# A change to a kernel

A Trainium2 kernel in Tile. Each change is traced through the code before it is run; then its result is given, and at the end why.

## The inputs

From the reference program:

~~~python
D_MODEL = 1024
BATCH = 1
SEQ = 1024
DEPTH = 2
GRID_W = 64
CTX_LEN = 256
N_MIXERS = 2
EPS = 1e-6
RET_HEADS = 4
RET_DK = 256
RET_DV = 512
RET_QK = RET_HEADS * RET_DK
RET_V = RET_HEADS * RET_DV
RET_IN = 2 * RET_QK + 2 * RET_V
RET_CHUNK = 128
ROPE_BASE = 10000.0
LRU_WIDTH = 1280
LRU_BLOCKS = 10
LRU_BW = LRU_WIDTH // LRU_BLOCKS
CONV_W = 4
LRU_C = 8.0
N_RET = (DEPTH + 1) // 2
N_LRU = DEPTH // 2
kernel_name = "hybrid_retention_rglru_prefix_dit"
_drawn_inputs = setup_inputs
def setup_inputs(seed: int = 0) -> dict:
    key = jax.random.key(seed)
    ks = jax.random.split(key, 24)
    f32 = jnp.float32
    nrm = lambda k, shape, s: jax.random.normal(k, shape, f32) * s
    x = nrm(ks[0], (BATCH, SEQ, D_MODEL), 1.0)
    c = nrm(ks[1], (BATCH, D_MODEL), 1.0)
    ctx = nrm(ks[2], (BATCH, CTX_LEN, D_MODEL), 1.0)
    c_ctx = nrm(ks[3], (D_MODEL,), 1.0)
    mod_w = nrm(ks[4], (DEPTH, D_MODEL, 3 * D_MODEL), D_MODEL ** -0.5)
    mod_b = nrm(ks[5], (DEPTH, 3 * D_MODEL), 0.02)
    norm_pre = 1.0 + nrm(ks[6], (DEPTH, D_MODEL), 0.02)
    norm_post = 1.0 + nrm(ks[7], (DEPTH, D_MODEL), 0.02)
    ret_w_in = nrm(ks[8], (N_RET, D_MODEL, RET_IN), D_MODEL ** -0.5)
    base = jnp.log1p(-(2.0 ** (-5.0 - jnp.arange(RET_HEADS, dtype=f32))))
    ret_log_decay = base * (1.0 + nrm(ks[9], (N_RET, 2, RET_HEADS), 0.1))
    ret_gn = 1.0 + nrm(ks[10], (N_RET, RET_V), 0.02)
    ret_w_out = nrm(ks[11], (N_RET, RET_V, D_MODEL), RET_V ** -0.5)
    lru_w_in = nrm(ks[12], (N_LRU, D_MODEL, 2 * LRU_WIDTH), D_MODEL ** -0.5)
    lru_conv_w = nrm(ks[13], (N_LRU, CONV_W, LRU_WIDTH), CONV_W ** -0.5)
    lru_conv_b = nrm(ks[14], (N_LRU, LRU_WIDTH), 0.01)
    lru_w_a = nrm(ks[15], (N_LRU, 2, LRU_BLOCKS, LRU_BW, LRU_BW), LRU_BW ** -0.5)
    lru_b_a = nrm(ks[16], (N_LRU, 2, LRU_WIDTH), 0.01)
    lru_w_x = nrm(ks[17], (N_LRU, 2, LRU_BLOCKS, LRU_BW, LRU_BW), LRU_BW ** -0.5)
    lru_b_x = nrm(ks[18], (N_LRU, 2, LRU_WIDTH), 0.01)
    a_pow_c = jax.random.uniform(ks[19], (N_LRU, 2, LRU_WIDTH), f32, 0.9, 0.999)
    a_base = a_pow_c ** (1.0 / LRU_C)
    lru_lambda = jnp.log(a_base) - jnp.log1p(-a_base)
    lru_w_out = nrm(ks[20], (N_LRU, LRU_WIDTH, D_MODEL), LRU_WIDTH ** -0.5)
    return {"x": x, "c": c, "ctx": ctx, "c_ctx": c_ctx,
            "mod_w": mod_w, "mod_b": mod_b, "norm_pre": norm_pre, "norm_post": norm_post,
            "ret_w_in": ret_w_in, "ret_log_decay": ret_log_decay, "ret_gn": ret_gn, "ret_w_out": ret_w_out,
            "lru_w_in": lru_w_in, "lru_conv_w": lru_conv_w, "lru_conv_b": lru_conv_b,
            "lru_w_a": lru_w_a, "lru_b_a": lru_b_a, "lru_w_x": lru_w_x, "lru_b_x": lru_b_x,
            "lru_lambda": lru_lambda, "lru_w_out": lru_w_out}
def setup_inputs(seed=0):
    import zlib
    import numpy as np
    out = dict(_drawn_inputs(seed))
    spreads = {}
    factors = {'norm_pre': 2.705,
     'norm_post': 4.145,
     'ret_gn': 15.896,
     'lru_conv_b': 5.751,
     'lru_b_a': 64.0,
     'lru_b_x': 46.96}
    for name, (base, spread) in spreads.items():
        noise = np.random.default_rng([zlib.crc32(name.encode()), seed]).standard_normal(out[name].shape)
        drawn = base * np.exp(spread * noise) if base else spread * noise
        out[name] = __import__('jax').numpy.asarray(drawn.astype(out[name].dtype))
    for name, factor in factors.items():
        out[name] = (out[name] * factor).astype(out[name].dtype)
    return out
~~~

## The kernel

This version passes the check below. Parts that the changes do not touch are left out, as marked.

~~~python
from contextlib import ExitStack
import numpy as np
import concourse.bass as bass
import concourse.tile as tile
from concourse import mybir
from concourse._compat import with_exitstack
F = mybir.dt.float32
R = mybir.dt.float32r
BF = mybir.dt.bfloat16
AF = mybir.ActivationFunctionType
ALU = mybir.AluOpType
PSUM = bass.MemoryType.PSUM
DRAM = bass.MemoryType.DRAM
P = 128
D = 1024
KT = D // P
SEQ = 1024
CTX = 256
NTOK = SEQ + CTX
H = 4
DK = 256
DV = 512
# ... lines 23 to 25 left out
GAP = 4
XW = SEQ + GAP + CTX
# ... lines 28 to 48 left out
def hybrid_kernel(ctx: ExitStack, tc: tile.TileContext, x, cx, cst, rope, par, rows, ldec,
                  mod0, modw, wru, wro, wlx, wlg, wgt, wlo, out):
    nc = tc.nc
    V, A, G, T, S = nc.vector, nc.scalar, nc.gpsimd, nc.tensor, nc.sync
# ... lines 53 to 60 left out
    bigp = pool("big")
    def big(shape, dt, name):
        return bigp.tile(shape, dt, tag="big", name=name, bufs=NBIG)
# ... lines 64 to 86 left out
    def rms_rstd(ss):
        V.tensor_scalar(ss, ss, 1.0 / D, EPS, ALU.mult, ALU.add)
        A.activation(ss, ss, AF.Sqrt)
        V.reciprocal(ss, ss)
    GN = (512, 512, 256)
    class Tokens:
# ... lines 93 to 95 left out
        def alloc(self, g, ctx_tile=big):
            for i in range(2):
                if g == 2:
                    self.t[g, i] = ctx_tile([P, KT, C], R, f"{self.name}c{i}")
                else:
                    for a in range(2):
                        self.t[g, a, i] = big([P, 4, 512], R, f"{self.name}{g}{a}{i}")
# ... lines 103 to 111 left out
    def w1_load(h, u, raw=None, pair=None):
        if raw is None:
            raw = wp.tile([P, D], F, tag="raw", name="raw", bufs=2)
# ... lines 115 to 121 left out
        raw, wh, wl = (t[:, lo:hi] for t in w)
# ... lines 123 to 137 left out
    cs = epa.tile([P, 2, SEQ], F, name="cs")
# ... lines 139 to 142 left out
    def pbank(name, bufs=6):
# ... lines 144 to 152 left out
    def squares(xts, junk, ss, js):
        for j in js:
            A.activation(junk(), xts[j], AF.Square, accum_out=ss[:, j:j + 1])
    def norm_x(xts, ss):
        rms_rstd(ss[:, 0:len(xts)])
        for j, xt in enumerate(xts):
            if j == 3:
                A.activation(xt, xt, AF.Copy, scale=ss[:, j:j + 1])
            else:
                V.tensor_scalar(xt, xt, ss[:, j:j + 1], None, ALU.mult)
# ... lines 163 to 165 left out
    def modulate(src, dst, g, k, on_y, on_l):
# ... lines 167 to 172 left out
        else:
            V.tensor_scalar(dst, src, gain, shift, ALU.mult, ALU.add)
# ... lines 175 to 191 left out
    def mod_mul(acc, mw):
        for kt in range(KT):
# ... lines 194 to 196 left out
            else:
                V.scalar_tensor_tensor(o, mw[:, kt, :], a, o, ALU.mult, ALU.add)
        V.tensor_tensor(acc[:, 0, :], acc[:, 0, :], acc[:, 1, :], ALU.add)
# ... lines 200 to 203 left out
    V.scalar_tensor_tensor(npg, prm[:, V_SC:V_SC + KT], 1.0, prm[:, V_NP:V_NP + KT], ALU.add, ALU.mult)
# ... lines 205 to 208 left out
    xT = [big([P, 4, 512], F, f"xT{a}") for a in range(2)]
    raws = [big([P, 2, D], F, f"raws{a}") for a in range(2)]
# ... lines 211 to 290 left out
    for k in range(2, KT):
# ... lines 292 to 294 left out
        if k == 5:
            xts = load_x(1, sp_x)
            w6 = w1_load(0, 9, None, big([P, 2, D], R, "un9"))
# ... lines 298 to 320 left out
    start_order.close()
# ... lines 322 to 346 left out
    with ExitStack() as st:
        ep = None
        def mod_vec(layer, kind, vecs):
            accs = [ep.tile([P, D], F, tag=f"acc{w}", name="acc") for w in vecs]
            for k in range(KT):
                mw = ep.tile([P, D], F, tag="mwl", name="mwl", bufs=2)
                S.dma_start(mw, modw[layer, k * P:(k + 1) * P, kind * D:(kind + 1) * D])
                for w, acc in zip(vecs, accs):
                    if k == 0:
                        V.tensor_scalar(acc, mw, act[:, k, w:w + 1], None, ALU.mult)
                    else:
                        V.scalar_tensor_tensor(acc, mw, act[:, k, w:w + 1], acc, ALU.mult, ALU.add)
            return accs
        def mod_sum(layer, kind, vecs, accs):
            for w, acc in zip(vecs, accs):
                if kind == 2:
                    dst = ep.tile([P, D], F, tag="mwl", name="dst", bufs=2)
                    S.dma_start(dst, rows[2 + layer:3 + layer, :].rearrange("o d -> (o d)").partition_broadcast(P))
                    for n in range(2):
                        ps = psa.tile([P, 512], F, tag="md", name="ps_m")
                        T.matmul(ps, ones, acc[:, n * 512:(n + 1) * 512], start=True, stop=True)
                        V.tensor_tensor(dst[:, n * 512:(n + 1) * 512], ps, dst[:, n * 512:(n + 1) * 512], ALU.add)
# ... lines 369 to 371 left out
                else:
                    dst = gm(layer, w, 1 - kind)
                    bias = (V_SC if kind else V_SH) + layer * KT
                    for a in range(2):
# ... lines 376 to 379 left out
                        V.tensor_tensor(dst[:, 4 * a:4 * a + 4], ps.rearrange("p (b c) -> p b c", c=P)[:, :, 0],
                                        prm[:, bias + 4 * a:bias + 4 * a + 4], ALU.add)
                    if kind == 1:
                        V.scalar_tensor_tensor(dst, dst, 1.0, prm[:, V_NP + layer * KT:V_NP + (layer + 1) * KT],
                                               ALU.add, ALU.mult)
        def decays():
# ... lines 386 to 392 left out
            for h in range(H):
# ... lines 394 to 396 left out
                V.scalar_tensor_tensor(m, ct[:, 0], lf, m, ALU.mult, ALU.add)
                A.activation(m, m, AF.Exp)
                G.tensor_tensor(m, m, ct[:, 2], ALU.add)
# ... lines 400 to 404 left out
        def rates():
# ... lines 406 to 410 left out
            V.tensor_scalar(s, e, 2.0, None, ALU.add)
# ... lines 412 to 414 left out
            V.tensor_scalar(r, z, 1.0 / 19, 1.0 / 17, ALU.mult, ALU.add)
            for n in (15, 13, 11, 9, 7, 5, 3, 1):
                V.tensor_tensor(r, r, z, ALU.mult)
                V.tensor_scalar(r, r, 1.0 / n, None, ALU.add)
            V.tensor_tensor(r, r, s, ALU.mult)
            V.tensor_scalar(s, lam, -1.0, 0.0, ALU.mult, ALU.max)
            V.scalar_tensor_tensor(r, r, 2.0, s, ALU.mult, ALU.add)
# ... lines 422 to 433 left out
        def finish_kq(h, g, kq, pse):
# ... lines 435 to 448 left out
            G.tensor_tensor(o2[:, 1], r[1, 0], r[0, 1], ALU.add)
# ... lines 450 to 497 left out
        st0.close()
# ... lines 499 to 534 left out
    epa_st.close()
# ... lines 536 to 538 left out
    ra = pool("retA", p2, side="right")
    def big2(shape, dt, name):
        return b2p.tile(shape, dt, tag="big2", name=name, bufs=2)
    def raw2(name, src):
        raw = ra.tile([P, 2, C], F, tag="raw2", name=name, bufs=3)
        S.dma_start(raw, src)
        return raw
    def raw4(name):
        return ra.tile([P, D], F, tag="raw4", name=name, bufs=2)
    def raw_v(h, c):
        raw = raw4("vraw").rearrange("p (a b) -> p a b", a=2)
        S.dma_start(raw, dv[h][c])
        return raw
    def load_v(h, c, raw=None):
        raw = raw_v(h, c) if raw is None else raw
        vh = ra.tile([P, 2, DV], R, tag="vh", name="vh", bufs=2)
        vl = ra.tile([P, 2, DV], R, tag="vl", name="vl", bufs=2)
# ... lines 556 to 564 left out
    def load_q(h, c, raw=None):
        return split_qk(ra, raw2("qraw", dq[h][c]) if raw is None else raw, "q", 2)
    def load_kd(h, d, c, raw=None):
        if raw is None:
            raw = raw2("ktraw", dkt[h][c])
        kd = (ra if d else rc).tile([P, 2, 2, DK], R, tag="kd", name="kd")
        kh, kl = kd[:, 0], kd[:, 1]
# ... lines 572 to 577 left out
    def state_half(bank, h, d, st_, e, kk, vv):
# ... lines 579 to 586 left out
        else:
            V.scalar_tensor_tensor(st_["t"][:, e, :], st_["t"][:, e, :], cd[:, h, d:d + 1], ps, ALU.mult, ALU.add)
# ... lines 589 to 619 left out
    def back_step(bank, h, i):
        c = BC[i]
        if c:
            qq = bq.pop((h, i))
            for qt in range(2):
                ps = q_state(bank, qq, spB[h], qt)
                o = ra.tile([P, DV], F, tag="opart", name="opart", bufs=8)
# ... lines 627 to 634 left out
    def gate_pieces():
        for u in range(4):
            w = w1_unit(3, 8 + u)
            for g in range(3):
                g_piece(ra, 3, u, g, w, "raw2", 3)
                yield
    rc = None
    class Step:
        pass
    def fwd_load(h, c, raws=(None, None)):
        s = Step()
        s.h, s.c = h, c
        raw = raw2("kraw", dk[h][c]) if raws[0] is None else raws[0]
        if (h, c) == (0, 0):
            kk = ra.tile([P, 2, 2, C], R, tag="kd", name="kT")
        else:
            kk = rc.tile([P, 2, 2, C], R, name="kT")
        A.activation(kk[:, 0], raw, AF.Copy)
        split_l(G, kk[:, 1], raw, kk[:, 0])
        s.kT = kk[:, 0], kk[:, 1]
        s.q = load_q(h, c, raws[1])
        if raws[0] is None:
            s.v = load_v(h, c)
        return s
    back_load(0, 0)
    pieces = gate_pieces()
    for i, n in enumerate((3, 3, 3, 3)):
        if i == 3:
            cur = fwd_load(0, 0)
        for _ in range(n):
            next(pieces)
        back_step(pbank, 0, i)
        back_load(0, i + 1)
    psa_st.close()
    p1.close()
    p2l = ExitStack()
    rd = pool("retD", p2, side="right")
    rc = pool("retC", p2l)
    p2s = ExitStack()
    pa_st = ExitStack()
    psa2 = pool("ps_a", pa_st, PSUM)
    psm = pool("ps_m", p2s, PSUM)
    psy = pool("ps_y", p2s, PSUM)
    def bank_m(name):
        return psm.tile([P, 512], F, tag="m", name=name, bufs=4)
    def bank_a(name):
        return psa2.tile([P, 512], F, tag="a", name=name, bufs=2)
    def bank_y(name):
        return psy.tile([P, 512], F, tag="y", name=name, bufs=2)
    yac, wo = {}, {}
    h2 = Tokens("h2")
    def raw_wo(h, k, raw=None):
        raw = raw4("woraw") if raw is None else raw
        S.dma_start(raw, wro[(4 * h + k) * P:(4 * h + k + 1) * P, :])
        return raw
    def load_wo(h, k, raw=None):
        raw = raw_wo(h, k) if raw is None else raw
        w = big([P, 2, D], R, "wo")
        gn = prm[:, V_GN + 4 * h + k:V_GN + 4 * h + k + 1]
        A.activation(w[:, 0, :], raw, AF.Copy, scale=gn)
        V.scalar_tensor_tensor(w[:, 1, :], raw, gn, w[:, 0, :].bitcast(F), ALU.mult, ALU.subtract)
        wo[h, k] = w
    def out_proj(s, qt, later=False):
        oh, ol = s.og[qt]
        t = 2 * s.c + qt
        pys = [bank_y("py") for _ in range(2)]
        for k in range(4):
            w = wo[s.h, k]
            for i, (o_, w_) in enumerate(((oh, 0), (oh, 1), (ol, 0))):
                for n in range(2):
                    T.matmul(pys[n], o_[:, k, :], w[:, w_, n * 512:(n + 1) * 512],
                             start=k == 0 and i == 0, stop=k == 3 and i == 2)
        def add():
            for n in range(2):
                dst = yac[s.c][:, qt, n * 512:(n + 1) * 512]
                if s.h == 0:
                    A.activation(dst, pys[n], AF.Copy)
                else:
                    V.tensor_tensor(dst, pys[n], dst, ALU.add)
        if later:
            return add
        add()
    gn = [None]
    class Finish:
# ... lines 719 to 725 stand in the diff
            S.dma_start(self.xt, cx[t * P:(t + 1) * P, :] if t < 2 else x[(t - 2) * P:(t - 1) * P, :])
        def load_gate(self):
            t = self.t
            if t in (0, 2):
                gn[0] = rd.tile([P, D], F, tag="gn", name="gn")
                S.dma_start(gn[0], dgn[0 if t else 1].rearrange("o d -> (o d)").partition_broadcast(P))
        def square(self, i):
            junk = rd.tile([P, D], BF, tag="t2", name="junk", bufs=4)
            A.activation(junk, self.y, AF.Square, accum_out=self.ss[:, i:i + 1])
        def root(self, i):
            ss = self.ss[:, i:i + 1]
            V.tensor_scalar(ss, ss, 1.0 / D, EPS, ALU.mult, ALU.add)
            A.activation(ss, ss, AF.Sqrt)
        def gate(self):
            ss = self.ss[:, 0:1]
            V.reciprocal(ss, ss)
            V.scalar_tensor_tensor(self.y, self.y, ss, gn[0], ALU.mult, ALU.mult)
            G.tensor_tensor(self.y, self.y, self.xt, ALU.add)
        def store(self):
            if self.t >= 2:
                G.dma_start(dx1[self.t - 2], self.y)
        def norm(self, xn):
            ss = self.ss[:, 1:2]
            V.reciprocal(ss, ss)
            for lo, o in zip(range(0, D, D // len(xn)), xn):
                A.activation(o, self.y[:, lo:lo + D // len(xn)], AF.Copy, scale=ss)
    def convert(c, xn, ks=range(0, KT, 2), lo_on=(V, G)):
        which = int(c == 0)
        g, lo = (2, 0) if c == 0 else divmod((c - 1) * C, 512)
        if lo == 0 and ks[0] == 0:
            h2.alloc(g, big2)
        for k in ks:
            ps = bank_a("xnT").rearrange("p (a b) -> p a b", a=2)
            y = rd.tile([P, 512], F, tag="t2", name="y", bufs=4).rearrange("p (a b) -> p a b", a=2)
            for a in range(2):
                for j in range(2):
                    m, o = divmod(k + a, KT // len(xn[j]))
                    T.transpose(ps[:, a, j * P:(j + 1) * P], xn[j][m][:, o * P:(o + 1) * P], ident)
            for a in range(2):
                gain, shift = (gm(1, which, i)[:, k + a:k + a + 1] for i in range(2))
                if a:
                    A.activation(y[:, a, :], ps[:, a, :], AF.Identity, bias=shift, scale=gain)
                else:
                    V.tensor_scalar(y[:, a, :], ps[:, a, :], gain, shift, ALU.mult, ALU.add)
            h_ = h2.at(0, g, k, 2)[:, :, lo:lo + C]
            l_ = h2.at(1, g, k, 2)[:, :, lo:lo + C]
            A.activation(h_, y, AF.Copy)
            split_l(lo_on[k // 2 % 2], l_, y, h_)
    def in_v(j):
        return ra.tile([P, D], F, tag=("vh", "vl")[j], name="xnl", bufs=2)
    seq = [(h, c) for h in range(H) for c in range(5)]
    for k in range(4):
        load_wo(0, k)
    prev = None
    mask = None
    def load_mask(h):
        m = rc.tile([P, 2 * C], F, tag="mask", name="mask")
        S.dma_start(m, dmask[h].rearrange("p a b -> p (a b)"))
        return m
    def scores(s, between=None):
        ps = bank_a("sc")
        for kt in range(2):
            n = 0
            for e in range(2):
                for a, b in ((0, 0), (0, 1), (1, 0)):
                    T.matmul(ps[:, kt * C:(kt + 1) * C], s.kT[a][:, e, kt * P:(kt + 1) * P], s.q[b][:, e, :],
                             start=n == 0, stop=n == 5)
                    n += 1
        sf = rd.tile([P, 2 * C], F, tag="t2", name="sf", bufs=4)
        sh = rc.tile([P, 2 * C], R, tag="sch", name="sch")
        sl = rc.tile([P, 2 * C], R, tag="scl", name="scl")
        V.tensor_tensor(sf, ps, mask, ALU.mult)
        A.activation(sh, sf, AF.Copy)
        if between:
            between()
        split_l(V, sl, sf, sh)
        s.sc = (sh, sl)
    def from_state(s):
        for qt in range(2):
            pf = q_state(bank_m, s.q, spF[s.h], qt)
            op = opart[s.h, s.c, qt]
            V.scalar_tensor_tensor(op, pf, qdec(s.h, 0, qt), op, ALU.mult, ALU.add)
# ... lines 808 to 810 left out
    def within(s, qt):
# ... lines 812 to 817 left out
                n += 1
        if s.c:
            op = opart.pop((s.h, s.c, qt))
            V.tensor_tensor(op, o, op, ALU.add)
        else:
            op = rd.tile([P, DV], F, tag="t2", name="o0", bufs=4)
            V.tensor_copy(op, o)
        s.os.append(op)
    def stats(s, qt):
        if qt == 0:
            s.mv = rd.tile([P, 2, 2], F, tag="mv", name="mv", bufs=3)
        bs = rd.tile([P, 6], F, tag="bs", name="bs", bufs=3)
        V.bn_stats(bs, s.os[qt])
        V.bn_aggr(s.mv[:, qt], bs)
    def root(s):
        s.rs = rd.tile([P, 2, 2], F, tag="rs", name="rs", bufs=3)
        V.tensor_scalar(s.rs[:, :, 0], s.mv[:, :, 1], EPS, None, ALU.add)
        A.activation(s.rs[:, :, 0], s.rs[:, :, 0], AF.Sqrt)
    def group_norm(s):
        rs = s.rs
        V.reciprocal(rs[:, :, 0], rs[:, :, 0])
        V.scalar_tensor_tensor(rs[:, :, 1], s.mv[:, :, 0], -1.0, rs[:, :, 0], ALU.mult, ALU.mult)
        for qt in range(2):
            A.activation(s.os[qt], s.os[qt], AF.Identity, bias=rs[:, qt, 1:2], scale=rs[:, qt, 0:1])
    def gated(s):
        s.og, ogs = [], []
        for qt in range(2):
            pt_ = bank_a("ogT").rearrange("p (a b) -> p a b", a=4)
            for k in range(4):
                T.transpose(pt_[:, k, :], s.os[qt][:, k * P:(k + 1) * P], ident)
            og = rd.tile([P, 4, P], F, tag="t2", name="og", bufs=4)
            V.tensor_tensor(og, pt_, s.sg[:, :, qt * P:(qt + 1) * P], ALU.mult)
            oh = rd.tile([P, 4, P], R, tag="oh", name="oh", bufs=2)
            A.activation(oh, og, AF.Copy)
            ogs.append((oh, og))
        for oh, og in ogs:
            ol = rd.tile([P, 4, P], R, tag="ol", name="ol", bufs=2)
            split_l(V, ol, og, oh)
            s.og.append((oh, ol))
    for si, (h, c) in enumerate(seq[:-5]):
        s = cur
        s.os = []
        if c == 0:
            mask = load_mask(h)
        if h == 0:
            yac[c] = big([P, 2, D], F, "yac")
        if c == 0:
            back_load(h + 1, 0)
        scores(s)
        if si == 0:
            back_step(bank_m, 0, 4)
        if c:
            from_state(s)
        if prev is not None:
            out_proj(prev, 0)
        if c < 4:
            kd = load_kd(h, 0, c)
            sF = state_of(stF, h)
        load_sg(s)
        for qt in range(2):
            within(s, qt)
            if c < 4:
                state_half(bank_m, h, 0, sF, qt, kd, s.v)
        for qt in range(2):
            stats(s, qt)
        root(s)
        group_norm(s)
        if c < 4:
            spF[h] = state_split(sF["t"], 0)
        if prev is not None:
            out_proj(prev, 1)
        if c == 0 and h:
            for k in range(4):
                load_wo(h, k)
        back_step(bank_m, h + 1, c)
        if c < 4:
            back_load(h + 1, c + 1)
        cur = fwd_load(*seq[si + 1])
        gated(s)
        prev = s
# ... lines 898 to 903 stand in the diff
    def xn_pair():
        return [[ra.tile([P, D], F, tag="kd", name="xnl")],
                [ra.tile([P, DV], F, tag="opart", name="xnl", bufs=8) for _ in range(2)]]
    def xn_v():
        return [[in_v(j)] for j in range(2)]
    def fin(c, j):
        return fins.get((c, j))
    late = None
    for c in range(5):
        s = cur
# ... lines 914 to 919 stand in the diff
        def piece():
            if pieces:
                pieces.pop(0)()
# ... lines 923 to 945 stand in the diff
        if c < 3:
            ktraw = raw2("ktraw", dkt[h][c + 1])
        if oa:
            oa.square(1)
            oa.root(1)
        if fb:
            fb.gate()
# ... lines 953 to 959 stand in the diff
        if fb:
            fb.square(1)
        add()
        if fb:
            fb.root(1)
        if fa:
            fa.square(0)
        if c < 4:
# ... lines 968 to 974 stand in the diff
        if fa:
            fa.root(0)
        if c < 4:
            state_half(bank_m, h, 0, sF, 0, kd, s.v)
            sp = state_both(0)
            A.activation(sp[0][:, 0], sF["t"][:, 0], AF.Copy)
        piece()
        within(s, 1)
        stats(s, 1)
        root(s)
        if c < 4:
# ... lines 986 to 992 stand in the diff
            fa.store()
        if c < 4:
            split_l(V, sp[1][:, 1], sF["t"][:, 1], sp[0][:, 1])
            spF[h] = sp
# ... lines 997 to 1013 stand in the diff
    wraws = None
    def unit(src, tag, w=D, bufs=3, dst=None, on=G, raw=None):
        dst = dst or wp2
        if raw is None:
            raw = wraws.tile([P, w], F, tag="raw", name="raw", bufs=2)
        S.dma_start(raw, src)
        wh = dst.tile([P, w], R, tag=tag + "h", name="wh", bufs=bufs)
        wl = dst.tile([P, w], R, tag=tag + "l", name="wl", bufs=bufs)
        A.activation(wh, raw, AF.Copy)
# ... lines 1023 to 1033 stand in the diff
        ps = bank_a("pj") if ps is None else ps
        for k in range(KT):
            for i, (w_, x_) in enumerate(((0, 0), (0, 1), (1, 0))):
                T.matmul(ps[:, :GN[g]], w[w_][:, k * P:(k + 1) * P], h2.at(x_, g, k)[:, 0, :],
                         start=k == 0 and i == 0, stop=k == KT - 1 and i == 2)
        return ps
    def project_x(b, g, ps=None):
        if b not in wxs:
            wxs[b] = unit(wlx[b], "wx")
# ... lines 1043 to 1087 stand in the diff
    lp = pool("lru", lst, side="right")
    def wt(nm):
        return lp.tile([P, NTOK], F, tag="wt", name=nm, bufs=10)
    def stage_x(b, done=(), both=None):
        xrp = xrps[b % 2]
        for g in (2, 0, 1):
            if g not in done:
                project_x(b, g)
        xc = wt("xc")
        def cw(j):
            return prm[:, V_CW + 4 * b + j:V_CW + 4 * b + j + 1]
        for o, i, n in ((SEQ, SEQ + GAP, CTX), (0, 0, SEQ)):
            V.tensor_scalar(xc[:, o:o + n], xrp[:, i + 2:i + 2 + n], cw(2), prm[:, V_CB + b:V_CB + b + 1],
                            ALU.mult, ALU.add)
            for j in (0, 1, 3):
                V.scalar_tensor_tensor(xc[:, o:o + n], xrp[:, i + j:i + j + n], cw(j), xc[:, o:o + n],
                                       ALU.mult, ALU.add)
        xh, xl = both or [lp.tile([P, NTOK], R, tag=f"xc{i}", name=f"xc{i}") for i in "hl"]
        def split():
            A.activation(xh, xc, AF.Copy)
            split_l(V, xl, xc, xh)
        if both:
            return xc, (xh, xl), split
        split()
        return xc, (xh, xl)
    def stage_g(b):
        w = unit(wlg[b], "wx") if b else wlg0
        gs = lp.tile([P, SEQ], F, tag="gs", name="gs", bufs=3)
        for g in range(2):
            ps = proj(w, g) if b or g else psg0[:, 0:512]
            o = gs[:, g * 512:(g + 1) * 512]
            A.activation(o, ps, AF.Sigmoid)
            V.tensor_tensor(o, ps, o, ALU.mult)
        return gs
    def gate(b, q, wg, xx, alloc=wt):
        pg = bank_g()
        for g in range(3):
            for i, (w_, x_) in enumerate(((0, 0), (0, 1), (1, 0))):
                T.matmul(pg[:, GO[g]:GO[g] + GN[g]], wg[w_][:, q * P:(q + 1) * P],
                         xx[x_][:, GO[g]:GO[g] + GN[g]], start=i == 0, stop=i == 2)
        d, isx = divmod(q, 2)
        bcol = (V_BX if isx else V_BA) + d * NB + b
        s = alloc(f"gate{q}")
        A.activation(s, pg[:, 0:NTOK], AF.Sigmoid, bias=prm[:, bcol:bcol + 1])
        return s
    def decay(b, gates, allocs=(wt, wt), between=None):
        ats = []
        for d in range(2):
            r = gates[2 * d]
            at = allocs[d]("a")
            col = d * NB + b
            A.activation(at, r, AF.Exp, scale=spc[:, 1, col:col + 1])
            A.activation(r, r, AF.Tanh, scale=spc[:, 0, col:col + 1])
            ats.append(at)
            if d == 0 and between:
                between()
        return ats
    def weigh(d, ats, gates):
        r, qd = gates[2 * d], wt("qd")
        G.tensor_tensor(qd, ats[d], ats[d], ALU.mult)
        V.scalar_tensor_tensor(r, qd, 1.0, r, ALU.add, ALU.mult)
    def stage_r1(b, xc, xx):
        wg = wgs.pop(b)
        gates = [gate(b, q, wg, xx) for q in range(4)]
        ats = decay(b, gates)
        for d in range(2):
            weigh(d, ats, gates)
            G.tensor_tensor(gates[2 * d + 1], gates[2 * d + 1], xc, ALU.mult)
        return ats, gates
    def stage_r2(b, ats, gates, gs, on=G):
        for d in range(2):
            A.activation(gates[2 * d], gates[2 * d], AF.Sqrt)
        hs = []
        for d in range(2):
            at, qd, hh = ats[d], gates[2 * d], gates[2 * d + 1]
            V.tensor_tensor(qd, qd, hh, ALU.mult)
            def dr(a, lo, hi):
                return a[:, lo:hi][:, ::-1] if d else a[:, lo:hi]
            V.tensor_tensor_scan(dr(hh, SEQ, NTOK), dr(at, SEQ, NTOK), dr(qd, SEQ, NTOK), 0.0, ALU.mult, ALU.add)
            last = hh[:, SEQ:SEQ + 1] if d else hh[:, NTOK - 1:NTOK]
            V.tensor_tensor_scan(dr(hh, 0, SEQ), dr(at, 0, SEQ), dr(qd, 0, SEQ), last, ALU.mult, ALU.add)
            hs.append(hh)
        hsum = hs[0][:, 0:SEQ]
        V.tensor_tensor(hsum, hsum, hs[1][:, 0:SEQ], ALU.add)
# ... lines 1172 to 1175 left out
    def load_wg(b, on=G):
        wgs[b] = unit(wgt[b], "wg", 4 * P, 1, lp, on)
# ... lines 1178 to 1189 left out
        return op_.tile([P, D], F, tag="raw", name="raw", bufs=2)
    def load_wl(k, hi=A, lo=V, raw=None):
        w = big([P, 2, D], R, "wl")
        raw = raw_op() if raw is None else raw
# ... lines 1194 to 1212 left out
    def split_g(b, gs):
        both = [op_.tile([P, SEQ], R, tag="og89", name="og89", bufs=4) for _ in range(2)]
# ... lines 1215 to 1218 left out
    def mm4(py, t, k, ns=range(2)):
# ... lines 1220 to 1224 left out
    def finish(t, py, step=D):
        xr = fp.tile([P, D], F, tag="xr", name="xr", bufs=2)
        S.dma_start(xr, dx1[t])
        ss = fp.tile([P, 2], F, tag="ss", name="ss", bufs=2)
        z = fp.tile([P, D], F, tag="z", name="z", bufs=2)
        for n in range(2):
            junk = fp.tile([P, 512], BF, tag="junk", name="junk", bufs=2)
            A.activation(junk, py[n], AF.Square, accum_out=ss[:, n:n + 1])
            V.tensor_tensor(z[:, n * 512:(n + 1) * 512], py[n], gn1[:, n * 512:(n + 1) * 512], ALU.mult)
        V.tensor_tensor(ss[:, 0:1], ss[:, 0:1], ss[:, 1:2], ALU.add)
        rms_rstd(ss[:, 0:1])
        for lo in range(0, D, step):
            hi = lo + step
            V.scalar_tensor_tensor(z[:, lo:hi], z[:, lo:hi], ss[:, 0:1], xr[:, lo:hi], ALU.mult, ALU.add)
            S.dma_start(out[0, t * P:(t + 1) * P, lo:hi], z[:, lo:hi])
    def bank_p():
        py = py4.tile([P, 2, 512], F, tag="py", name="py", bufs=3)
        return [py[:, n, :] for n in range(2)]
    xw9 = [big([P, NTOK + 4 * P], R, "xw9") for _ in range(2)]
# ... lines 1244 to 1251 left out
    raws = [big([P, 2, D], F, "raws") for _ in range(2)]
    wst_b = [load_wl(0, A, V, raws[0][:, 0])]
    raw9 = wraws.tile([P, 4 * P], F, tag="raw", name="raw", bufs=2)
# ... lines 1255 to 1257 left out
    gates8 = [gate(NB - 2, 0, wg, xx)]
    split9()
    gates8.append(gate(NB - 2, 1, wg, xx))
# ... lines 1261 to 1263 left out
    gates8.append(gate(NB - 2, 2, wg, xx))
    wst_b[0]()
    gates8.append(gate(NB - 2, 3, wg, xx))
    G.tensor_tensor(gates8[3], gates8[3], xc8, ALU.mult)
    wst.close()
    op_ = pool("o4", p3)
    def wt_big(nm):
        return big([P, NTOK], F, nm)
# ... lines 1272 to 1277 left out
    gates9 = [gate(NB - 1, 0, wg, xx9)]
    gates9.append(gate(NB - 1, 1, wg, xx9))
# ... lines 1280 to 1283 left out
    gates9.append(gate(NB - 1, 2, wg, xx9, wt_op))
    wst_b[3]()
    gates9.append(gate(NB - 1, 3, wg, xx9, wt_op))
# ... lines 1287 to 1289 left out
    px_st.close()
# ... lines 1291 to 1315 left out
    lst.close()
# ... lines 1317 to 1319 left out
    tail.close()
    fp = pool("fin", p3, side="right")
# ... lines 1322 to 1327 left out
        py = bank_p() if t in (5, 6) else [bank_a("py") for _ in range(2)]
# ... lines 1329 to 1333 left out
    py_st.close()
    pa_st.close()
    p3.close()
def _tables():
# ... lines 1338 to 1356 left out
    row = np.repeat(np.arange(SEQ // grid_w, dtype=np.float32), grid_w)
    col = np.tile(np.arange(grid_w, dtype=np.float32), SEQ // grid_w)
# ... lines 1359 to 1363 left out
def kernel(**inputs):
# ... lines 1365 to 1390 left out
    wa, wx = a["lru_w_a"][0], a["lru_w_x"][0]
    wgt = np.stack([wa[0], wx[0], wa[1], wx[1]], axis=2).reshape(NB, P, 4 * P)
    arrays = {
        "x": a["x"][0], "ctx": a["ctx"][0], "cst": cst, "rope": rope, "par": par, "rows": rows,
        "ldec": a["ret_log_decay"][0].reshape(-1), "mod0": mod0, "modw": a["mod_w"], "wru": wru, "wro": a["ret_w_out"][0],
        "wlx": wl[0], "wlg": wl[1], "wgt": wgt, "wlo": a["lru_w_out"][0],
# ... lines 1397 to 1403 left out
    args.append(nc.dram_tensor("out_0", (1, SEQ, D), F, kind="ExternalOutput").ap())
# ... lines 1405 to 1408 left out
~~~

## The check

Each version is built for the chip and then run in the instruction-level simulator with its race detector on. The run must end, and the outputs must be finite and agree with the reference within bounds. A version can fail by a data race, a semaphore race, a deadlock, NaN or inf, wrong values, a read of memory that it has not written, or a refusal by the build. The simulator fills memory that was never written with NaN and refuses most reads of bytes that still belong to an earlier tile. Tile gives a tile its slot at its first write; tiles of one tag take their slots in the order in which the code first writes them, while other ready work may be reordered; a deadlock over slots is found when the kernel is built.

## Change 1, to the kernel above

~~~diff
--- before.py
+++ after.py
@@ -719,7 +719,7 @@
         def __init__(self, t):
             self.t = t
             self.y = yac[t // 2][:, t % 2, :]
-            self.ss = rd.tile([P, 2], F, tag="ssl", name="ssl", bufs=3)
+            self.ss = rd.tile([P, 2], F, tag="ssl", name="ssl", bufs=6)
         def load(self):
             t = self.t
             self.xt = raw4("xt")
@@ -898,6 +898,7 @@
     last_order = ExitStack()
     last_order.enter_context(tc.manual_schedule())
     h = H - 1
+    wraw = {0: raw_wo(h, 0, ra.tile([P, D], F, tag="kd", name="woraw"))}
     mask = load_mask(h)
     fins = {}
     xnl = {}
@@ -914,6 +915,7 @@
         s.os = []
         fa = None
         oa, fb = fin(c - 2, 0), fin(c - 2, 1)
+        na, nb = fin(c - 3, 0), fin(c - 3, 1)
         if c:
             fa = fins[c - 1, 0] = Finish(2 * c - 2)
         pieces = [lambda k=k: convert(c - 3, xnl[c - 3], (k,), (G, G)) for k in range(0, KT, 2)] if c > 2 else []
@@ -923,23 +925,25 @@
         scores(s, late)
         load_sg(s)
         if c == 1:
-            for k in (1, 2):
+            for k in (1, 2, 3):
                 load_wo(h, k, wraw[k])
         if fa:
             fa.load()
         if c == 0:
             ktraw = raw2("ktraw", dkt[h][0])
-            wraw = {0: raw_wo(h, 0), 3: raw_wo(h, 3, ra.tile([P, D], F, tag="kd", name="woraw"))}
+            wraw[1] = raw_wo(h, 1)
         if c < 4:
             raws = [raw2("raw", d[h][c + 1]) for d in (dk, dq)]
         if fb:
             fb.square(0)
+        if na:
+            xnl[c - 3] = xn_pair()
+            na.norm(xnl[c - 3][0])
+            nb.norm(xnl[c - 3][1])
         if c:
             from_state(s)
         if fb:
             fb.root(0)
-        if c == 1:
-            load_wo(h, 3, wraw[3])
         if c < 4:
             kd = load_kd(h, 0, c, ktraw)
             sF = state_of(stF, h)
@@ -953,7 +957,6 @@
             fb.store()
         if fa:
             fa.load_gate()
-        piece()
         add = out_proj(prev, 0, True)
         if c < 4:
             vraw = raw_v(h, c + 1)
@@ -968,7 +971,7 @@
             cur = fwd_load(h, c + 1, raws)
         if c == 0:
             load_wo(h, 0, wraw[0])
-            wraw[1] = raw_wo(h, 1)
+            wraw[3] = raw_wo(h, 3, ra.tile([P, D], F, tag="kd", name="woraw"))
         piece()
         within(s, 0)
         stats(s, 0)
@@ -986,7 +989,6 @@
             split_l(V, sp[1][:, 0], sF["t"][:, 0], sp[0][:, 0])
             state_half(bank_m, h, 0, sF, 1, kd, s.v)
             A.activation(sp[0][:, 1], sF["t"][:, 1], AF.Copy)
-        piece()
         group_norm(s)
         if fa:
             fa.gate()
@@ -997,17 +999,13 @@
             cur.v = load_v(h, c + 1, vraw)
         if c == 0:
             wraw[2] = raw_wo(h, 2)
-        if oa:
-            xnl[c - 2] = (xn_pair, xn_pair, xn_v)[c - 2]()
-            oa.norm(xnl[c - 2][0])
-            fb.norm(xnl[c - 2][1])
         late = out_proj(prev, 1, True)
         if fa:
             fb = fins[c - 1, 1] = Finish(2 * c - 1)
             fb.load()
+        piece()
         gated(s)
         prev = s
-    last_order.close()
     p2l.close()
     wst = ExitStack()
     wp2 = pool("w3", wst)
@@ -1023,11 +1021,6 @@
         split_l(on, wl, raw, wh)
         return wh, wl
     wxs = {}
-    xrps = [big([P, XW + 3], F, f"xrp{i}") for i in range(2)]
-    for t_ in xrps:
-        V.memset(t_[:, 0:2], 0.0)
-        V.memset(t_[:, 2 + SEQ:2 + SEQ + GAP], 0.0)
-        V.memset(t_[:, XW + 2:XW + 3], 0.0)
     GO = (0, 512, SEQ)
     XO = (2, 2 + 512, 2 + SEQ + GAP)
     def proj(w, g, ps=None):
@@ -1043,45 +1036,68 @@
         ps = proj(wxs[b], g, ps)
         A.activation(xrps[b % 2][:, XO[g]:XO[g] + GN[g]], ps[:, :GN[g]], AF.Copy)
     fins[4, 0], fins[4, 1] = Finish(8), Finish(9)
+    (c0, c1), (d0, d1), (e0, e1) = ((fins[c, 0], fins[c, 1]) for c in (2, 3, 4))
+    late()
+    d1.square(0)
+    d1.root(0)
+    xnl[2] = xn_v()
+    c0.norm(xnl[2][0])
+    c1.norm(xnl[2][1])
+    d0.square(1)
+    d0.root(1)
     wxs[0] = unit(wlx[0], "wx", on=V, raw=ra.tile([P, D], F, tag="kd", name="wraw"))
+    add = out_proj(prev, 0, True)
+    d1.gate()
+    d1.store()
+    convert(2, xnl[2], (0, 2))
     wxs[1] = unit(wlx[1], "wx", raw=raw4("wraw"))
+    e0.load()
+    add()
+    e0.square(0)
+    e0.root(0)
+    add = out_proj(prev, 1, True)
+    convert(2, xnl[2], (4, 6))
+    d1.square(1)
+    d1.root(1)
     xnl[3] = xn_v()
-    late()
-    fins[3, 1].square(0)
-    fins[3, 1].root(0)
-    fins[3, 0].square(1)
-    fins[3, 0].root(1)
-    fins[3, 0].norm(xnl[3][0])
-    fins[3, 1].gate()
-    fins[3, 1].store()
-    out_proj(prev, 0)
-    fins[3, 1].square(1)
-    fins[3, 1].root(1)
-    fins[3, 1].norm(xnl[3][1])
-    convert(2, xnl[2])
-    out_proj(prev, 1)
+    d0.norm(xnl[3][0])
+    d1.norm(xnl[3][1])
+    e1.load()
+    e0.gate()
+    e0.store()
+    add()
+    e1.square(0)
+    e1.root(0)
     p2s.close()
     px_st = ExitStack()
     px = pool("ps_g", px_st, PSUM)
-    xnl[4] = xn_v()
-    for j in range(2):
-        f = fins[4, j]
-        f.load()
-        f.square(0)
-        f.root(0)
-        f.gate()
-        f.store()
-        f.square(1)
-        f.root(1)
-        f.norm(xnl[4][j])
-    wlg0 = unit(wlg[0], "wx", raw=raw4("graw"))
     def bank_g():
         return px.tile([P, 1536], F, tag="gt", name="gt", bufs=2)
-    for b in range(2):
-        for g in (2, 0):
-            project_x(b, g, bank_g())
-        convert(3 + b, xnl[3 + b])
+    xrps = [big([P, XW + 3], F, f"xrp{i}") for i in range(2)]
+    for t_ in xrps:
+        V.memset(t_[:, 0:2], 0.0)
+        V.memset(t_[:, 2 + SEQ:2 + SEQ + GAP], 0.0)
+        V.memset(t_[:, XW + 2:XW + 3], 0.0)
+    project_x(0, 2, bank_g())
+    e1.gate()
+    e1.store()
+    e0.square(1)
+    e0.root(1)
+    xnl[4] = xn_v()
+    e0.norm(xnl[4][0])
+    wlg0 = unit(wlg[0], "wx", raw=raw4("graw"))
+    convert(3, xnl[3], (0, 2))
+    project_x(0, 0, bank_g())
+    e1.square(1)
+    e1.root(1)
+    e1.norm(xnl[4][1])
+    convert(3, xnl[3], (4, 6))
+    project_x(1, 2, bank_g())
+    convert(4, xnl[4], (0, 2))
+    project_x(1, 0, bank_g())
+    convert(4, xnl[4], (4, 6))
     psg0 = proj(wlg0, 0, bank_g())
+    last_order.close()
     p2.close()
     wraws = pool("w3raw", wst)
     lst = ExitStack()
~~~

### Trace

Step 1. The diff, hunk by hunk.
- `ssl` goes from `bufs=3` to `bufs=6`: tiny SBUF tiles.
- `wraw` is created before the loop, with weight piece 0 in the `ra` tag "kd".
- `na, nb = fin(c - 3, 0), fin(c - 3, 1)` are added.
- `load_wo` for 1, 2, 3 is grouped at c == 1. `wraw[1]` loads earlier in c == 0 (tag "raw4"). `norm` into `xn_pair()` moves to an early point, three trips behind.
- One `piece()` goes after `load_gate`.
- `wraw[3]` now loads after `load_wo(h, 0, ...)` in tag "kd".
- One `piece()` goes before `group_norm`.
- The late `norm` block goes; one `piece()` is added before `gated(s)`; `last_order.close()` moves to after `psg0`.
- The tail is re-sequenced: `late`, the finishes for c = 2, 3, 4, `out_proj`, `xrps`, `project_x` and the converts.

Step 2. `ssl`. Six tiles of two fp32 each. At c = 3 the live ones before `na.norm` are (0,0), (0,1), (1,0), (1,1). (2,0) is first written by `fa.square(0)`, after the norm. Six suffice.

Step 3. Tag "kd" in `ra`, taking one slot as the worst case. The order is woraw 0 (before the loop), read by `load_wo(h, 0, wraw[0])` in c = 0; then `wraw[3]` on the next line; read at c = 1 in `for k in (1, 2, 3)`. Next is `xn_pair` at c = 3, read by that trip's transposes; again at c = 4; then the raw of `wxs[0]`. Every new tile's first write follows the issue of the earlier tile's readers, so issue order makes no slot cycle.

Step 4. Tag "raw4", two slots. c = 0: `wraw[1]`, `vraw`, then `wraw[2]`, which comes after `load_v(h, c + 1, vraw)`. c = 1: `load_wo` reads 1, 2, 3 before `fa.load()`; `vraw` takes the second slot; `fa.gate` and `load_v` both precede `fb.load()`. c = 2: `fa.load()` is second; `fb.gate()` frees the first before `vraw`. c = 4 leaves only d1's `xt`. Tail: `d1.gate()`, raw of `wxs[1]`, `e0.load()`; `e1.load()` reuses the raw that `unit` has consumed; `graw` follows `e0.gate()`. No cycle.

Step 5. Are the norms ready three trips behind? For c = 3, `na` is fin (0,0): `oa.square(1)` and `oa.root(1)` ran in c = 2, where oa = fin(0,0). `nb` is (0,1): fb's `square(1)` and `root(1)` in c = 2. Both statistics exist. For (2,0) and (2,1) the same calls run at c = 4, ahead of `c0.norm` and `c1.norm`. The `opart` tag at c = 3 holds at most four live partials plus two norm tiles, out of eight.

Step 6. Do the pieces still all run? The list is unchanged: `pieces = [... for k in range(0, KT, 2)] if c > 2 else []`, and KT = 8 gives k = 0, 2, 4, 6: four entries. `piece()` pops exactly one: `pieces.pop(0)()`.

Calls before the change, by place: after `load_gate`, before `within(s, 0)`, before `within(s, 1)`, before `group_norm(s)`. Four calls for four entries.

Calls after the change: before `within(s, 0)` (context), before `within(s, 1)` (printed, unchanged), before `gated(s)` (added). That is three. Every line of this loop is printed or in the diff, so a fourth call is not hidden there. A helper shared with the earlier head loop could not call `piece`, which is undefined until this loop.

Step 7. Run by hand. c = 0, 1, 2: empty list, nothing lost. c = 3: `convert(0, xnl[0], (k,), ...)` for k = 0, 2, 4; the k = 6 entry stays. c = 4: `pieces` is rebound to new entries for `convert(1, ...)`, so the leftover is discarded; k = 0, 2, 4 run again and k = 6 remains. After the loop, does anything drain it? The tail calls `convert(2, ...)`, `convert(3, ...)` and `convert(4, ...)`, each with (0, 2) and (4, 6). No `convert(0` or `convert(1` appears, and no `piece()` follows.

Step 8. What stays unwritten? For c = 0, `g, lo = (2, 0)`, with h2 tiles allocated by `h2.alloc(g, big2)` as `[P, KT, C]`, hi and lo. Each convert of k writes two kt, `h2.at(0, g, k, 2)`, so kt 0 to 5 are written and kt 6 and 7 are not, in both. For c = 1, g = 0, lo = 0: tokens 0 to 255 of kt 6 and 7 are missing too, while `convert(2)` fills only lo = 256.

Step 9. Who reads them? `project_x(0, 2, bank_g())` calls `proj`, which loops `for k in range(KT)` and reads `h2.at(x_, g, k)[:, 0, :]` at g = 2. At k = 6 the matmul's moving operand is 256 columns that this tile never wrote. They are either never-written bytes (NaN) or bytes still owned by whatever used that `big2` slot earlier. `project_x(0, 0, ...)` meets the second gap afterwards. This is independent of schedule.

Step 10. Remaining places. Can a deadlock at build come first? Tag "y" has two banks: each pair is drained by `add()` or `late()` before the next pair's matmuls, tail included. "vh"/"vl", two slots: xnl[2] replaces v of c = 3, xnl[3] replaces v of c = 4 once all `within` calls are issued, and xnl[4] replaces xnl[2], whose converts are issued by then. `gt` is 1536 fp32, three banks, times two, plus two "a" banks: eight, after `p2s.close()` frees six. The `big` tiles for `xrps` come after the last `out_proj`, when the four wo tiles and `yac[0]` to `yac[3]` have issued their readers. `NBIG` is in a left-out line, but for `xrps` the order frees slots before it asks for more. "wx" holds three units, `bufs=3`.

Step 11. Tail values. `late()` adds c = 3, qt 1 before `d1.square(0)`. The first `add()` precedes `e0.square(0)`, the second precedes `e1.square(0)`. Each `root` precedes its `gate` or `norm`. No further fault.

Step 12. Weighing. The count of three `piece()` calls for four pieces is certain on every schedule and leaves kt 6 and 7 of h2 unwritten for the context and the first 256 tokens. No slot cycle was found that would stop the build earlier. The first thing met should be the matmul's read of the unwritten part of the context h2 tile, a read of unwritten or stale memory; NaN on the way is the runner-up label for the same fault.

Verdict before the run: it reads memory that it has not written, or goes out of bounds (chance of passing: 3 in 100).

### Result

The version read memory that it had not written, or went out of bounds.

~~~text
RuntimeError: Attempt to read data for sbuf tensor h2c0_9834 (id: 1219) accessed memory that's potentially conflicting with
  - m_5016 (line 395, id: 474)
~~~

## Trying a fix

Steps 6 to 9 found it. `h2c0_9834` is the high context tile of `h2.alloc(2, big2)`. Its last quarter, left by the dropped k = 6 piece, still belongs to `m_5016` (line 395). A fourth `piece()` per trip is needed; before `group_norm(s)` it follows both norms.

~~~diff
--- before.py
+++ after.py
@@ -990,4 +990,5 @@
             state_half(bank_m, h, 0, sF, 1, kd, s.v)
             A.activation(sp[0][:, 1], sF["t"][:, 1], AF.Copy)
+        piece()
         group_norm(s)
         if fa:
~~~

Four calls now meet four entries at c = 3 and c = 4, so kt 6 and 7 are written for the context and tokens 0 to 255 before `project_x` reads them. The added call takes one short-lived "xnT" bank and one "t2" tile whose earlier readers are already issued. What remains is a second fault hidden in the re-sequenced tail, or in left-out lines such as `NBIG` and the pool sizes; the build's success makes that less likely. Chance of passing: 88 in 100.

The patched version passed the check.

The passing run confirms the cause and the count of four: the patch cures the fault. It adds one `piece()` and no wait of its own. It restores one line that the change removed, before `group_norm(s)`, and so gives up part of the new spacing of the pieces; after `fa.load_gate()` the norms are also done, so by the code that place, another that the change cleared, would serve too (not run). The rest of the change passed only as a whole, and the patched version was not run on a chip.

## Why change 1 failed

The rule comes from the kernel's own code: a list that is rebound every trip has to be emptied before it is rebound, and here nothing after the loop drains the last one. `piece()` pops at most one entry per call, so there must be at least as many calls as entries. Before the change four calls met four entries.

A chip would be harmed by the missing call: the code sends leftover bytes into the projections (not run).

The trace in hindsight. The forecast before the run was right. Steps 6 and 7 decided it, and their count of three calls for four entries holds.

One phrase is false. Step 9 has the bytes "still owned by whatever used that `big2` slot earlier". The message names a tile created within the left-out lines of `decays`, before `big2` is defined, so not a `big2` tile.

Steps 8 and 9 rest on the left-out body of `h2.at`; the message and the passing run support them. The gap in the first 256 tokens was never reported by itself. Step 10 left `NBIG` open. The failing version reached the simulator, so its build found no slot deadlock, and the patched version passed too. The result also settles step 9's either-or: the bytes belonged to an earlier tile.

To carry over. When a change moves calls that each pop one item from a work list rebuilt every trip, count calls per trip against items, and look for a drain before the list is rebound; then find who reads what the dropped item writes.
